# A change to a kernel

A Trainium2 kernel in Tile for eight cores. Each change is traced through the code before it is run; then its result is given, and at the end why.

## The inputs

From the reference program:

~~~python
D_MODEL = 1024
BATCH = 1
SEQ = 256
DEPTH = 1
CTX_LEN = 256
GRID_W = 64
N_MOD = 6
EPS = 1e-6
A_HEADS = 8
A_HEAD_DIM = 128
A_WIDTH = A_HEADS * A_HEAD_DIM
A_CHUNK = 64
B_GROUPS = 8
B_GROUP_DIM = 128
B_WIDTH = B_GROUPS * B_GROUP_DIM
B_CHUNK = 128
B_ROWS_PER_CHUNK = B_CHUNK // GRID_W
N_EXPERTS = 32
TOP_K = 4
D_EXPERT = 1024
SWIGLU_LIMIT = 7.0
SWIGLU_ALPHA = 1.702
MOE_BLOCK = 256
SPLITS = (A_WIDTH, A_WIDTH, A_WIDTH, A_WIDTH, A_WIDTH, B_WIDTH, B_WIDTH, D_MODEL, D_MODEL)
IN_WIDTH = 5 * A_WIDTH + 2 * B_WIDTH + 2 * D_MODEL
kernel_name = "hybrid_hgrn2_chunkmlp_moe_dit_block"
_drawn_inputs = setup_float32
def setup_float32(seed: int = 0) -> dict:
    key = jax.random.key(0)
    ks = jax.random.split(key, 24)
    nrm = lambda k, shape, s: s * jax.random.normal(k, shape, jnp.float32)
    L, E, F = DEPTH, N_EXPERTS, D_EXPERT
    return {
        'x': nrm(ks[0], (BATCH, SEQ, D_MODEL), 1.0),
        'c': nrm(ks[1], (BATCH, D_MODEL), 1.0),
        'ctx': nrm(ks[2], (BATCH, CTX_LEN, D_MODEL), 1.0),
        'c_ctx': nrm(ks[3], (D_MODEL,), 1.0),
        'norm1_g': 1.0 + nrm(ks[4], (L, D_MODEL), 0.02),
        'norm2_g': 1.0 + nrm(ks[5], (L, D_MODEL), 0.02),
        'w_mod': nrm(ks[6], (L, D_MODEL, N_MOD * D_MODEL), 0.5 * D_MODEL ** -0.5),
        'b_mod': nrm(ks[7], (L, N_MOD * D_MODEL), 0.02),
        'w_in': nrm(ks[8], (L, D_MODEL, IN_WIDTH), D_MODEL ** -0.5),
        'lb_fwd': nrm(ks[9], (L + 1, A_WIDTH), 0.1),
        'lb_bwd': nrm(ks[10], (L + 1, A_WIDTH), 0.1),
        'gnorm_g': 1.0 + nrm(ks[11], (L, A_HEAD_DIM), 0.02),
        'w_s': nrm(ks[12], (L, B_GROUPS, B_CHUNK, B_CHUNK), B_CHUNK ** -0.5),
        'b_s': nrm(ks[13], (L, B_GROUPS, B_CHUNK), 0.02),
        'w_branch_a': nrm(ks[14], (L, A_WIDTH, D_MODEL), A_WIDTH ** -0.5),
        'w_branch_b': nrm(ks[15], (L, B_WIDTH, D_MODEL), B_WIDTH ** -0.5),
        'w_out': nrm(ks[16], (L, D_MODEL, D_MODEL), D_MODEL ** -0.5),
        'w_router': nrm(ks[17], (L, D_MODEL, E), D_MODEL ** -0.5),
        'b_router': nrm(ks[18], (L, E), 0.01),
        'w1': nrm(ks[19], (L, E, D_MODEL, 2 * F), D_MODEL ** -0.5),
        'b1': nrm(ks[20], (L, E, 2 * F), 0.02),
        'w2': nrm(ks[21], (L, E, F, D_MODEL), F ** -0.5),
        'b2': nrm(ks[22], (L, E, D_MODEL), 0.02),
        'final_g': 1.0 + nrm(ks[23], (D_MODEL,), 0.02),
    }
def setup_float32(seed=0):
    import zlib
    import numpy as np
    out = dict(_drawn_inputs(seed))
    spreads = {}
    factors = {'ctx': 8.0,
     'c_ctx': 8.0,
     'norm1_g': 7.722,
     'norm2_g': 15.235,
     'lb_fwd': 8.0,
     'lb_bwd': 8.0,
     'gnorm_g': 8.0,
     'b_s': 8.0,
     'b_router': 38.012,
     'b1': 30.936,
     'b2': 64.0,
     'final_g': 8.121}
    for name, (base, spread) in spreads.items():
        noise = np.random.default_rng([zlib.crc32(name.encode()), seed]).standard_normal(out[name].shape)
        drawn = base * np.exp(spread * noise) if base else spread * noise
        out[name] = __import__('jax').numpy.asarray(drawn.astype(out[name].dtype))
    for name, factor in factors.items():
        out[name] = (out[name] * factor).astype(out[name].dtype)
    return out
def setup_inputs():
    return {k: jnp.asarray(v).astype(jnp.bfloat16) for k, v in setup_float32(0).items()}
~~~

## The kernel

This version passes the check below. Parts that the changes do not touch are left out, as marked.

~~~python
from concourse import mybir
import concourse.bass as bass
from concourse.kernels.custom_comms.mesh import (
    tile_mesh_einops_device,
)
BF = mybir.dt.bfloat16
F32 = mybir.dt.float32
I32 = mybir.dt.int32
U32 = mybir.dt.uint32
A = mybir.ActivationFunctionType
OP = mybir.AluOpType
AX = mybir.AxisListType
GROUPS = [list(range(8))]
C8 = ("core_a", "core_b", "hbm")
EPS = 1e-6
CAP = 64
DED = 12
NB = (9, 3, 3)
SEQ = [(e, j) for e in range(2) for j in range(12)] + [(e, j) for h in (range(8), range(8, 12)) for e in (2, 3) for j in h]
QO = (0, 2, 1, 3)
def input_shard_spec():
    return {
# ... lines 23 to 37 left out
def kernel(tc, ins, outs):
    nc = tc.nc
    V, S, T, G, SY = nc.vector, nc.scalar, nc.tensor, nc.gpsimd, nc.sync
    out = outs[0]
    SYNC = mybir.DependencyInfo(mybir.DependencyClass.Sync, mybir.DependencyReason.DATA)
    def gather(dst, src, pat, stream=None):
        tile_mesh_einops_device(tc, dst, src, repeat=pat, replica_groups=GROUPS, stream=stream)
    def rsq(dst, src, eps):
        G.tensor_scalar(dst, src, eps, None, OP.add)
        return G.tensor_tensor(dst, dst, negh[:, 0:dst.shape[1]], OP.pow)
    pid_v = nc.vector.partition_id()
    with tc.sbuf_pool(name="const", bufs=1) as cp, tc.sbuf_pool(name="wt", bufs=DED) as wp, tc.sbuf_pool(name="early", bufs=1) as pe:
        xg = cp.tile([128, 8, 194], F32, name="xg")
        with tc.sbuf_pool(name="ph1", bufs=1) as p1, tc.psum_pool(name="ps1", bufs=7) as pp1:
            def bank(dt=F32, shape=(128, 512), name="bk"):
                return pp1.tile(list(shape), dt, name=name, tag="bk")
            xt = pe.tile([128, 4, 1024], BF, name="xt", tag="E2")
            SY.dma_start(out=xt[:, 0:2], in_=ins["x"][0].rearrange("(t p) d -> p t d", p=128))
            SY.dma_start(out=xt[:, 2:4], in_=ins["ctx"][0].rearrange("(t p) d -> p t d", p=128))
            rows = p1.tile([16, 128], BF, name="rows")
            SY.dma_start(out=rows[0:8, :], in_=ins["c"][0].rearrange("(k p) -> k p", p=128))
            SY.dma_start(out=rows[8:16, :], in_=ins["c_ctx"].rearrange("(k p) -> k p", p=128))
            wm = pe.tile([128, 8, 768], BF, name="wm", tag="E1")
# ... lines 61 to 63 left out
            bm = p1.tile([6, 128], BF, name="bm")
            rowb = p1.tile([21, 128], BF, name="rowb")
# ... lines 66 to 68 left out
            wr = p1.tile([128, 32], BF, name="wr")
            SY.dma_start(out=wr[:], in_=ins["w_router"][0])
            pid_sp = nc.sync.partition_id()
            wi = pe.tile([128, 9, 8, 128], BF, name="wi", tag="E4")
            winv = ins["w_in"][0].rearrange("(k p) (s h c) -> p k s h c", p=128, s=9, h=8)
            ORDER = [6, 5, 2, 3, 0, 1, 4, 7, 8]
# ... lines 75 to 78 left out
            ws = p1.tile([128, 128], BF, name="ws")
            late += [SY.dma_start(out=ws[:], in_=ins["w_s"][0, 0])]
            bsr = p1.tile([1, 128], BF, name="bsr")
            late += [SY.dma_start(out=bsr[:], in_=ins["b_s"][0])]
            wbb = p1.tile([128, 8, 128], BF, name="wbb")
            late += [SY.dma_start(out=wbb[:], in_=ins["w_branch_b"][0].rearrange("(k p) c -> p k c", p=128))]
            wba = p1.tile([128, 8, 128], BF, name="wba")
            late += [SY.dma_start(out=wba[:], in_=ins["w_branch_a"][0].rearrange("(k p) c -> p k c", p=128))]
            xs = p1.tile([128, 2, 128], BF, name="xs")
            wo = p1.tile([128, 8, 128], BF, name="wo")
            late += [SY.dma_start(out=wo[:], in_=ins["w_out"][0].rearrange("(k p) c -> p k c", p=128))]
            brt = cp.tile([128, 32], BF, name="brt")
            late += [SY.dma_start(out=brt[:], in_=ins["b_router"][:, :].broadcast_to([128, 32]))]
            b1t = cp.tile([4, 2048], BF, name="b1t")
            late += [SY.dma_start(out=b1t[:], in_=ins["b1"][0])]
            b2t = cp.tile([4, 1024], BF, name="b2t")
            late += [SY.dma_start(out=b2t[:], in_=ins["b2"][0])]
            fgr = cp.tile([128, 256], BF, name="fgr")
            late += [SY.dma_start(out=fgr[64 * b:64 * b + 64], in_=ins["final_g"].rearrange("(a b n) -> b a n", a=2, b=2)[b].unsqueeze(1).broadcast_to([2, 32, 256])) for b in range(2)]
            pieces = {}
            def after(dma, *prods):
                for p in prods:
                    tc.add_manual_dep(dma.ins, p.ins.name, SYNC, reason="exchange first")
            dead = []
            def load(n, prods=()):
                e, j = SEQ[n]
                if DED <= n < DED + 13:
                    if not dead:
                        tag, cnt = (("E1", 3), ("E3", 4), ("E4", 4), ("E2", 2))[(DED, DED + 3, DED + 7, DED + 11).index(n)]
                        big = pe.tile([128, cnt, 2048], BF, name="w" + tag, tag=tag)
                        dead.extend(big[:, m] for m in range(cnt))
                    tile = dead.pop(0)
                else:
                    tile = wp.tile([128, 2048], BF, name="wt", tag="wt")[:]
# ... lines 113 to 125 left out
            idb = cp.tile([128, 128], BF, name="idb")
            V.memset(idb[:], 1.0)
            G.affine_select(out=idb[:], in_=idb[:], pattern=[[-1, 128]], compare_op=OP.is_equal, fill=0.0, base=0, channel_multiplier=1)
            idf = p1.tile([128, 128], F32, name="idf")
            V.memset(idf[:], 1.0)
            G.affine_select(out=idf[:], in_=idf[:], pattern=[[-1, 128]], compare_op=OP.is_equal, fill=0.0, base=0, channel_multiplier=1)
            onesb = cp.tile([128, 128], BF, name="onesb")
            V.memset(onesb[:], 1.0)
            onesm = cp.tile([128, 128], BF, name="onesm")
            V.memset(onesm[:], 1.0 / 128)
            negh = cp.tile([128, 2], F32, name="negh")
            V.memset(negh[:], -0.5)
            epst = cp.tile([128, 1], F32, name="epst")
            V.memset(epst[:], EPS)
            onesf = cp.tile([128, 128], F32, name="onesf")
            V.memset(onesf[:], 1.0)
            sel6 = p1.tile([6, 6, 2, 2], BF, name="sel6")
# ... lines 143 to 145 left out
            mF = p1.tile([128, 64], I32, name="mF")
            mB = p1.tile([128, 64], I32, name="mB")
# ... lines 148 to 152 left out
            with tc.manual_schedule(engines={mybir.EngineType.Activation, mybir.EngineType.PE, mybir.EngineType.DVE}):
# ... lines 154 to 157 left out
                pr = bank(BF, (128, 16), "pr")
                T.transpose(pr[:], rows[:], idb[0:16, 0:16])
                ssq = p1.tile([128, 4], F32, name="ssq")
                rs1 = p1.tile([128, 4], F32, name="rs1")
                junk = p1.tile([128, 1024], BF, name="junk", tag="T4")
                junk2 = p1.tile([128, 1024], BF, name="junk2", tag="DE")
                xn = pe.tile([128, 4, 1024], F32, name="xn", tag="E3")
                def scale(t):
                    V.tensor_scalar(xn[:, t], xt[:, t], rs1[:, t:t + 1], None, OP.mult)
                def sumsq(t, eng):
                    if eng is S:
                        S.activation(junk[:], xt[:, t], A.Square, scale=1.0 / 32, accum_out=ssq[:, t:t + 1])
                    else:
                        V.tensor_tensor_reduce(junk2[:], xt[:, t], xt[:, t], 1.0 / 1024, 0.0, OP.mult, OP.add, ssq[:, t:t + 1])
                ccol = p1.tile([128, 16], F32, name="ccol")
                csg = p1.tile([128, 16], F32, name="csg")
                sc = p1.tile([128, 2, 2, 8], BF, name="sc")
# ... lines 175 to 185 left out
                for t in range(3):
                    scale(t)
                def later(inst):
                    after(inst, nrm)
                triu = cp.tile([128, 128], BF, name="triu")
                later(G.memset(triu[:], 1.0))
                later(G.affine_select(out=triu[:], in_=triu[:], pattern=[[1, 128]], compare_op=OP.is_ge, fill=0.0, base=0, channel_multiplier=-1))
                sel4 = cp.tile([4, 4, CAP], BF, name="sel4")
                later(G.memset(sel4[:], 1.0))
                later(G.affine_select(out=sel4[:], in_=sel4[:], pattern=[[-1, 4], [0, CAP]], compare_op=OP.is_equal, fill=0.0, base=0, channel_multiplier=1))
                iot = cp.tile([128, CAP], F32, name="iot")
                later(G.iota(out=iot[:], pattern=[[1, CAP]], base=1, channel_multiplier=0, allow_small_or_imprecise_dtypes=True))
                ioe = cp.tile([128, 32], F32, name="ioe")
                later(G.iota(out=ioe[:], pattern=[[1, 32]], base=0, channel_multiplier=0, allow_small_or_imprecise_dtypes=True))
                bq = cp.tile([128, 128], F32, name="bq")
# ... lines 201 to 203 left out
                SC = p1.tile([128, 2, 256], BF, name="SC")
                later(G.memset(SC[:], 0.0))
                kh = p1.tile([128, 2, 256], BF, name="kh")
                later(G.memset(kh[:], 0.0))
                Xc = p1.tile([128, 2, 2, 257], F32, name="Xc")
                later(G.memset(Xc[:, :, :, 0:1], 0.0))
                iop = cp.tile([128, 16], F32, name="iop")
                later(G.iota(out=iop[:], pattern=[[-1, 16]], base=0, channel_multiplier=1, allow_small_or_imprecise_dtypes=True))
                mk8 = cp.tile([128, 8, 128], BF, name="mk8")
                later(G.memset(mk8[:], 0.0))
                pt = {}
                def turn(k, ts):
                    if k not in pt:
                        pt[k] = bank(F32, (128, 512), "pt")
                    for t in ts:
                        T.transpose(pt[k][:, 128 * t:128 * t + 128], xn[:, t, 128 * k:128 * k + 128], idf[:])
# ... lines 220 to 222 left out
                for k in range(8):
                    if k == 6:
                        after(wil[2], mmk)
                    for j in range(6):
                        mmk = T.matmul(pm[:, j], wm[:, k, 128 * j:128 * j + 128], sc[:, :, :, k], start=(k == 0 and j == 0), stop=False, skip_group_check=True)
                T.matmul(pm[:], bm[:], sel6[:], start=False, stop=True, skip_group_check=True)
                msg1 = p1.tile([128, 12], F32, name="msg1")
                m1 = V.tensor_reduce(msg1[:].rearrange("p (j c) -> p j c", c=2), pm[:].rearrange("p j h c -> p j c h"), AX.X, OP.add)
                for i in wil[3:]:
                    after(i, m1)
                modg = cp.tile([128, 8, 12], F32, name="modg")
                gather(modg[:], msg1[:], "R p f -> S p R f", stream="m")
                prb = bank(BF, (128, 21), "prb")
                T.transpose(prb[:], rowb[:], idb[0:21, 0:21])
                cols = cp.tile([128, 21], F32, name="cols")
                V.tensor_copy(cols[:], prb[:])
# ... lines 239 to 242 left out
                dl = p1.tile([128, 2], F32, name="dl")
                V.tensor_tensor(dl[:], cols[:, 16:20:2], cols[:, 17:20:2], OP.subtract)
                lb = p1.tile([128, 2], F32, name="lb")
                olb = p1.tile([128, 2], F32, name="olb")
                nolb = p1.tile([128, 2], F32, name="nolb")
# ... lines 248 to 251 left out
                A1 = p1.tile([128, 2, 8], F32, name="A1")
                for c in range(2):
                    V.scalar_tensor_tensor(A1[:, c], mod[:, 8:16, c], 1.0, cols[:, 0:8], OP.add, OP.mult)
                A2 = cp.tile([128, 8], F32, name="A2")
                own = p1.tile([128, 3], F32, name="own")
                hT = pe.tile([128, 8, 512], BF, name="hT", tag="E2")
                def zA(s, n, ps=None):
                    ps = bank(F32, (128, n), "A")[:] if ps is None else ps
                    for k in range(8):
                        T.matmul(ps, wi[:, s, k], hT[:, k, 0:n], start=(k == 0), stop=(k == 7), skip_group_check=True)
                    return ps
                for k in range(8):
# ... lines 264 to 269 left out
                for k in range(8):
                    for t in range(2):
                        T.matmul(pv[:, t], hT[:, k, 128 * t:128 * t + 128], wi[:, 6, k], start=(k == 0 and t == 0), stop=(k == 7), skip_group_check=True)
                    T.matmul(pu_[:], wi[:, 5, k], hT[:, k, 0:256], start=(k == 0), stop=(k == 7), skip_group_check=True)
                er = p1.tile([128, 256], F32, name="er", tag="Ta")
                S.activation(er[:], pv[:].rearrange("p t c -> p (t c)"), A.Erf, scale=0.7071067811865476)
                eu = p1.tile([128, 256], F32, name="eu", tag="Tc")
                S.activation(eu[:], pu_[:], A.Erf, scale=0.7071067811865476)
                vg = p1.tile([128, 2, 128], F32, name="vg")
                V.scalar_tensor_tensor(vg[:].rearrange("p t c -> p (t c)"), er[:], 1.0, pv[:].rearrange("p t c -> p (t c)"), OP.add, OP.mult)
                msg2 = p1.tile([128, 12], F32, name="msg2")
# ... lines 281 to 287 left out
                stg = p1.tile([128, 8, 12], F32, name="stg")
                gather(stg[:], msg2[:], "R p f -> S p R f", stream="s")
                ug = p1.tile([128, 256], F32, name="ug")
# ... lines 291 to 295 left out
                wrs = p1.tile([128, 32], F32, name="wrs")
                V.tensor_scalar(wrs[:], wr[:], own[:, 1:2], None, OP.mult)
                wrf = p1.tile([128, 32], F32, name="wrf")
                V.tensor_copy(wrf[:], wr[:])
                s2b = p1.tile([128, 128], F32, name="s2b")
                V.tensor_scalar(s2b[:], onesf[:], own[:, 2:3], None, OP.mult)
                sg = p1.tile([128, 2, 512], F32, name="sg", tag="T4")
                kl = p1.tile([128, 2, 2, 512], F32, name="kl", tag="KL")
# ... lines 304 to 310 left out
                def sigm(name, ps):
                    u = p1.tile([128, 256], F32, name=name)
                    V.tensor_scalar(u[:], ps, -43.0, None, OP.max)
                    S.activation(u[:], u[:], A.Exp, scale=-1.0)
                    S.activation(u[:], u[:], A.Ln, bias=onesf[:, 0:1])
                    S.activation(u[:], u[:], A.Exp, scale=-1.0)
                    return u
                pzq = zA(0, 256)
                qq = sigm("qq", pzq)
                de = p1.tile([128, 4, 2, 256], F32, name="de", tag="DE")
# ... lines 321 to 325 left out
                g3 = p1.tile([128, 3, 2, 4], F32, name="g3")
                def scan(d, c):
                    V.tensor_tensor_scan(Xc[:, d, c, 1:257], onesf[:, 0:1].broadcast_to([128, 256]), lf[:, d, 256 * c:256 * c + 256], 0.0, OP.mult, OP.add)
                for d in range(2):
# ... lines 330 to 340 left out
                qs = p1.tile([128, 2, 256], BF, name="qs")
                ks = p1.tile([128, 2, 256], BF, name="ks")
                qb = p1.tile([128, 2, 256], BF, name="qb")
                ke = p1.tile([128, 2, 256], BF, name="ke")
                kd = p1.tile([128, 2, 256], BF, name="kd")
# ... lines 346 to 351 left out
                for t in range(4):
                    for k in range(8):
                        T.matmul(pvt[:, t], hT[:, k, 128 * t:128 * t + 128], wi[:, 1, k], start=(k == 0 and t == 0), stop=(k == 7), skip_group_check=True)
                vt = p1.tile([128, 4, 128], BF, name="vt")
                S.copy(vt[:], pvt[:])
                pzo = zA(4, 256)
                pzg = pp1.tile([128, 2, 256], F32, name="pzg", tag="gate", bufs=1)
                for i in range(2):
                    for k in range(8):
                        T.matmul(pzg[:, i], wi[:, 7 + i, k], hT[:, k, 0:256], start=(i == 0 and k == 0), stop=(k == 7), skip_group_check=True)
                pw = bank(BF, (128, 128), "pw")
                T.transpose(pw[:], ws[:], idb[:])
                wsT = p1.tile([128, 128], BF, name="wsT")
                V.tensor_copy(wsT[:], pw[:])
                mv = p1.tile([128, 2, 2], F32, name="mv")
                rv = p1.tile([128, 2], F32, name="rv")
                vn = p1.tile([128, 2, 128], BF, name="vn")
# ... lines 369 to 375 left out
                kT = p1.tile([128, 8, 128], BF, name="kT")
                def turnk(h, src):
                    pk = bank(BF, (128, 4, 128), "pk")
                    for d in range(2):
                        for t in range(2):
                            T.transpose(pk[:, 2 * d + t], src[:, d, 128 * t:128 * t + 128], idb[:])
                    V.tensor_copy(kT[:, h:h + 4], pk[:])
                turnk(0, ke)
# ... lines 384 to 408 left out
                psb = bank(F32, (128, 288), "psb")
                T.matmul(psb[:, 256:288], s2b[:], wrf[:], start=True, stop=True, skip_group_check=True)
                for t in range(2):
                    V.tensor_scalar(vn[:, t], vg[:, t], mv[:, t, 0:1], rv[:, t:t + 1], OP.subtract, OP.mult)
                    tt = slice(128 * t, 128 * t + 128)
                    T.matmul(psb[:, tt], vn[:, t], wsT[:], start=False, stop=False, skip_group_check=True)
                    T.matmul(psb[:, tt], onesb[0:1, :], bsr[:], start=False, stop=True, skip_group_check=True)
                turnk(4, kd)
                ps0 = bank(F32, (128, 2, 128), "ps0")
                for d in range(2):
                    for t in range(2):
                        T.matmul(ps0[:, d], kT[:, 4 + 2 * d + t], vt[:, 2 + t], start=(t == 0 and d == 0), stop=(t == 1), skip_group_check=True)
                St = p1.tile([128, 4, 2, 128], F32, name="St", tag="T4")
                Sp = p1.tile([128, 4, 2, 128], BF, name="Sp")
# ... lines 423 to 430 left out
                msgb = p1.tile([128, 160], F32, name="msgb")
                V.scalar_tensor_tensor(msgb[:, 0:128].bitcast(BF), ug[:], 0.5, psb[:, 0:256], OP.mult, OP.mult)
                V.tensor_copy(msgb[:, 128:160], psb[:, 256:288])
                ygb = p1.tile([128, 8, 160], F32, name="ygb")
                gather(ygb[:], msgb[:], "R p f -> S p R f", stream="b")
                po = bank(F32, (128, 256), "po")
                for n in range(4):
                    for d in range(2):
                        c = n if d == 0 else 3 - n
                        cc = slice(64 * c, 64 * c + 64)
                        T.matmul(po[:, cc], Sp[:, n, d], qb[:, d, cc], start=(n == 0 and d == 0), stop=False, skip_group_check=True)
                for t in range(2):
                    tt = slice(128 * t, 128 * t + 128)
                    for d in range(2):
                        T.matmul(po[:, tt], vt[:, t], SC[:, d, tt], start=False, stop=(d == 1), skip_group_check=True)
                osq = p1.tile([128, 256], BF, name="osq")
                S.activation(osq[:], po[:], A.Square)
                pq = bank(F32, (128, 256), "pq")
                T.matmul(pq[:], onesm[:], osq[:], start=True, stop=True)
                ro = p1.tile([128, 256], F32, name="ro")
# ... lines 451 to 453 left out
                msg3 = p1.tile([128, 256], BF, name="msg3")
                m3 = V.tensor_tensor(msg3[:], so[:], ro[:], OP.mult)
                yga = p1.tile([128, 8, 256], BF, name="yga")
# ... lines 457 to 461 left out
                gs = p1.tile([128, 2, 256], F32, name="gs")
# ... lines 463 to 465 left out
                for t in range(2):
                    T.transpose(px[:, 128 * t:128 * t + 128], xs[:, t], idb[:])
                xT = p1.tile([128, 256], F32, name="xT", tag="Ta")
                V.tensor_copy(xT[:], px[:])
# ... lines 470 to 478 left out
                msg4 = p1.tile([128, 256], BF, name="msg4")
                m4 = V.tensor_tensor(msg4[:], gs[:, 0], gs[:, 1], OP.add)
                mg = p1.tile([128, 8, 256], BF, name="mg")
# ... lines 482 to 485 left out
                pidf = cp.tile([128, 1], F32, name="pidf")
# ... lines 487 to 491 left out
                sw = cp.tile([128, 225], BF, name="sw")
                V.memset(sw[:], 0.0)
                with nc.allow_low_precision("zeros and ones"):
                    V.tensor_reduce(sw[:, 97:128:2], idb[:].rearrange("k (a c) -> k c a", a=8), AX.X, OP.add)
                cb = cp.tile([128, 32], F32, name="cb")
                V.tensor_reduce(cb[:], ygb[:, :, 128:160].rearrange("p r n -> p n r"), AX.X, OP.add)
# ... lines 498 to 501 left out
                xN = p1.tile([128, 2, 128], F32, name="xN", tag="Tb")
                xNb = p1.tile([128, 2, 128], BF, name="xNb")
                xq = p1.tile([128, 2, 128], BF, name="xq")
                msg5 = p1.tile([128, 194], F32, name="msg5")
# ... lines 506 to 508 left out
                for t in range(2):
# ... lines 510 to 512 left out
                    T.matmul(pst[:, 33 * t:33 * t + 32], xN[:, t], wrs[:], start=True, stop=True)
                    T.transpose(pxn[:, t], xNb[:, t], idb[:])
                    T.matmul(pst[:, 33 * t + 32:33 * t + 33], xq[:, t], onesb[:, 0:1], start=True, stop=True)
                m5a = V.tensor_copy(msg5[:, 0:128].bitcast(BF), pxn[:].rearrange("p t d -> p (t d)"))
                m5 = S.copy(msg5[:, 128:194], pst[:])
                gather(xg[:], msg5[:], "R p f -> S p R f", stream="x")
                g2r = cp.tile([128, 1024], F32, name="g2r")
                dg = p1.tile([128, 8, 128], BF, name="dg")
                dh = p1.tile([128, 8, 128], BF, name="dh")
                g2h = p1.tile([128, 8], BF, name="g2h")
# ... lines 523 to 525 left out
                for h in range(2):
                    pg = bank(F32, (128, 4, 128), "pg")
                    for k in range(4):
                        T.matmul(pg[:, k], dg[:, 4 * h + k], idb[:], start=True, stop=False)
                        T.matmul(pg[:, k], dh[:, 4 * h + k], idb[:], start=False, stop=True)
                    S.copy(g2r[:, 512 * h:512 * h + 512], pg[:].rearrange("p k n -> p (k n)"))
            while nxt < DED + 13:
                load(nxt, (m5, m5a))
                nxt += 1
        with tc.sbuf_pool(name="ph2", bufs=1) as p2, tc.psum_pool(name="ps2", bufs=1) as pp2:
            def bank2(dt=F32, shape=(128, 512), name="b2", tag="Y"):
                return pp2.tile(list(shape), dt, name=name, tag=tag, bufs=2)
            xgb = xg[:].rearrange("p r f -> p (r f)").bitcast(BF).rearrange("p (r f) -> p r f", r=8)
            wd = bank2(F32, (128, 512), "wd", "B")
            for _ in range(6):
                T.matmul(wd[:], idb[:], mk8[:, 0:4], start=True, stop=True)
            ss = p2.tile([128, 2], F32, name="ss")
            V.tensor_reduce(ss[:], xg[:, :, 160:194:33].rearrange("p r n -> p n r"), AX.X, OP.add)
            rs2 = p2.tile([128, 2], F32, name="rs2")
            S.activation(rs2[:], ss[:], A.Ln, bias=epst[:])
            S.activation(rs2[:], rs2[:], A.Exp, scale=-0.5)
            st = p2.tile([128, 66], F32, name="st")
            V.tensor_reduce(st[:], xg[:, :, 128:194].rearrange("p r n -> p n r"), AX.X, OP.add)
            xnb = p2.tile([128, 2, 8, 128], BF, name="xnb")
            for t in range(2):
                S.activation(xnb[:, t], xgb[:, :, 128 * t:128 * t + 128], A.Copy, scale=rs2[:, t:t + 1])
            lg = p2.tile([128, 2, 32], F32, name="lg")
            m8 = p2.tile([128, 2, 8], F32, name="m8")
            ix = p2.tile([128, 2, 8], U32, name="ix")
# ... lines 555 to 560 left out
            hit = p2.tile([128, 2, 4, 4], F32, name="hit")
            own4 = ioe[:, bass.ds(pid_v * 4, 4)].unsqueeze(1).unsqueeze(3).broadcast_to([128, 2, 4, 4])
            V.tensor_tensor(hit[:], own4, ix[:, :, 0:4].unsqueeze(2).broadcast_to([128, 2, 4, 4]), OP.is_equal)
            mo = p2.tile([128, 2, 4], F32, name="mo")
            V.tensor_reduce(mo[:], hit[:], AX.X, OP.add)
            mob = p2.tile([128, 2, 4], BF, name="mob")
            V.tensor_copy(mob[:], mo[:])
            prk = bank2(F32, (128, 2, 4), "prk", "A")
            T.matmul(prk[:, 0], triu[:], mob[:, 0], start=True, stop=True)
            T.matmul(prk[:, 1], onesb[:], mob[:, 0], start=False, stop=False, skip_group_check=True)
            T.matmul(prk[:, 1], triu[:], mob[:, 1], start=False, stop=True, skip_group_check=True)
            sl = p2.tile([128, 2, 4], F32, name="sl")
            V.tensor_tensor(sl[:], prk[:], mo[:], OP.mult)
            OH = [p2.tile([128, 2, 2, CAP], BF, name="OH%d" % q) for q in range(2)]
            hg = [p2.tile([128, 8, 2, CAP], BF, name="hg%d" % q) for q in range(2)]
            def slots(q):
                V.tensor_tensor(OH[q][:], iot[:].unsqueeze(1).unsqueeze(1).broadcast_to([128, 2, 2, CAP]), sl[:, :, 2 * q:2 * q + 2].unsqueeze(3).broadcast_to([128, 2, 2, CAP]), OP.is_equal)
            def tokens(q):
                for k in range(8):
                    pgt = bank2(F32, (128, 2 * CAP), "pgt", "YBC"[k % 3] if q == 0 else "YC"[k % 2])
                    for t in range(2):
                        T.matmul(pgt[:], xnb[:, t, k], OH[q][:, t].rearrange("p e s -> p (e s)"), start=(t == 0), stop=(t == 1))
                    dst = hg[q][:, k].rearrange("p e s -> p (e s)")
                    if k % 2 or q:
                        V.tensor_scalar(dst, pgt[:], A2[:, k:k + 1], mod[:, 24 + k, 0:1], OP.mult, OP.add)
                    else:
                        S.activation(dst, pgt[:], A.Identity, scale=A2[:, k:k + 1], bias=mod[:, 24 + k, 0:1])
            slots(0)
            tokens(0)
            slots(1)
            nm = p2.tile([128, 2], F32, name="nm")
            V.tensor_scalar(nm[:], m8[:, :, 0], -1.0, None, OP.mult)
            ex = p2.tile([128, 2, 4], F32, name="ex")
            sm = p2.tile([128, 2], F32, name="sm")
            for t in range(2):
                S.activation(ex[:, t], m8[:, t, 0:4], A.Exp, bias=nm[:, t:t + 1], accum_out=sm[:, t:t + 1])
            V.reciprocal(sm[:], sm[:])
            wo_ = p2.tile([128, 2, 4], F32, name="wo_")
            V.tensor_tensor(hit[:], hit[:], ex[:].unsqueeze(2).broadcast_to([128, 2, 4, 4]), OP.mult)
            V.tensor_reduce(wo_[:], hit[:], AX.X, OP.add)
            V.tensor_tensor(wo_[:], wo_[:], sm[:].unsqueeze(2).broadcast_to([128, 2, 4]), OP.mult)
            OW = [p2.tile([128, 2, 2, CAP], BF, name="OW%d" % q) for q in range(2)]
            cw = [p2.tile([128, 2, 128], BF, name="cw%d" % q) for q in range(2)]
            def weights(q):
                G.tensor_tensor(OW[q][:], OH[q][:], wo_[:, :, 2 * q:2 * q + 2].unsqueeze(3).broadcast_to([128, 2, 2, CAP]), OP.mult)
                pwt = bank2(BF, (128, 2, 128), "pwt", "C")
                for t in range(2):
                    T.transpose(pwt[:, t], OW[q][:, t].rearrange("p e s -> p (e s)"), idb[:])
                V.tensor_copy(cw[q][:], pwt[:])
            over = p2.tile([128, 2, 4], F32, name="over")
            V.scalar_tensor_tensor(over[:], sl[:], float(CAP), wo_[:], OP.is_gt, OP.mult)
            pcn = bank2(F32, (128, 4), "pcn", "C")
            for t in range(2):
                T.matmul(pcn[:], onesb[:], mob[:, t], start=(t == 0), stop=(t == 1))
            cnt = p2.tile([128, 1], I32, name="cnt")
            V.tensor_reduce(cnt[:], pcn[:], AX.X, OP.max)
            with tc.manual_schedule(engines={mybir.EngineType.Activation}):
                ysb = [p2.tile([128, 1024], BF, name="ysb%d" % q) for q in range(2)]
                def overflow():
                    big = [pe.tile([128, c, 2048], BF, name="o" + g, tag=g) for g, c in (("E1", 3), ("E3", 4), ("E4", 4), ("E2", 2))]
                    ow = [b[:, m] for b, c in zip(big, (3, 4, 4, 2)) for m in range(c)]
                    id3 = p2.tile([128, 3, 128], BF, name="id3")
                    V.memset(id3[:], 0.0)
                    V.tensor_copy(id3[:, 1], idb[:])
                    with tc.For_i(0, 4) as e:
                        for j in range(12):
                            if j < 8:
                                G.dma_start(out=ow[j], in_=ins["w1"][0, bass.ds(e, 1)].rearrange("o (k p) f -> p k (o f)", p=128)[:, j])
                            else:
                                G.dma_start(out=ow[j].rearrange("p (a f) -> p a f", a=8), in_=ins["w2"][0, bass.ds(e, 1)].rearrange("o (k p) f -> p k (o f)", p=128)[:, :, 256 * QO[j - 8]:256 * QO[j - 8] + 256])
                        es = p2.tile([4, 128], BF, name="es")
                        V.tensor_copy(es[:], sel4[:, bass.ds(e, 1), 0:1].rearrange("p a b -> p (a b)").broadcast_to([4, 128]))
                        ove = p2.tile([128, 2], F32, name="ove")
                        V.tensor_copy(ove[:].unsqueeze(2), over[:, :, bass.ds(e, 1)])
                        with tc.For_i(0, 2) as t:
                            ov_ = p2.tile([128, 1], F32, name="ov_", bufs=1)
                            V.tensor_copy(ov_[:], ove[:, bass.ds(t, 1)])
                            xd = p2.tile([128, 8, 128], BF, name="xd", bufs=1)
                            V.tensor_copy(xd[:].unsqueeze(1), xnb[:, bass.ds(t, 1)])
                            ids = p2.tile([128, 2, 128], BF, name="ids", bufs=1)
                            V.tensor_copy(ids[:, 0:1], id3[:, bass.ds(1 - t, 1)])
                            V.tensor_copy(ids[:, 1:2], id3[:, bass.ds(2 - t, 1)])
                            hd = p2.tile([128, 8, 128], BF, name="hd", bufs=1)
                            ph = bank2(BF, (128, 8, 128), "ph")
                            for k in range(8):
                                T.transpose(ph[:, k], xd[:, k], idb[:])
                            for k in range(8):
                                V.tensor_scalar(hd[:, k], ph[:, k], A2[:, k:k + 1], mod[:, 24 + k, 0:1], OP.mult, OP.add)
                            ad = p2.tile([128, 1024], BF, name="ad", bufs=1)
                            at = p2.tile([128, 8, 128], BF, name="at", bufs=1)
                            for f in range(2):
                                pzd = [bank2(F32, (128, 512), "pd%d" % i) for i in range(2)]
                                for i in range(2):
                                    ff = slice(1024 * i + 512 * f, 1024 * i + 512 * f + 512)
                                    T.matmul(pzd[i][:], es[:], b1t[:, ff], start=True, stop=False)
                                    for k in range(8):
                                        T.matmul(pzd[i][:], hd[:, k], ow[k][:, ff], start=False, stop=(k == 7))
                                gd = p2.tile([128, 512], F32, name="gd", bufs=1)
                                sd = p2.tile([128, 512], F32, name="sd", bufs=1)
                                V.tensor_scalar(gd[:], pzd[0][:], 7.0, None, OP.min)
                                S.activation(sd[:], gd[:], A.Sigmoid, scale=1.702)
                                V.tensor_tensor(gd[:], gd[:], sd[:], OP.mult)
                                V.tensor_scalar(sd[:], pzd[1][:], 7.0, -7.0, OP.min, OP.max)
                                V.scalar_tensor_tensor(ad[:, 512 * f:512 * f + 512], sd[:], 1.0, gd[:], OP.add, OP.mult)
                            pat = bank2(BF, (128, 8, 128), "pat")
                            for j in range(8):
                                T.transpose(pat[:, j], ad[:, 128 * j:128 * j + 128], idb[:])
                            V.tensor_copy(at[:], pat[:])
                            for m in range(4):
                                mm = slice(256 * m, 256 * m + 256)
                                pyd = bank2(F32, (128, 256), "pyd")
                                T.matmul(pyd[:], es[:], b2t[:, mm], start=True, stop=False)
                                for j in range(8):
                                    T.matmul(pyd[:], at[:, j], ow[8 + QO[m]].rearrange("p (a f) -> p a f", a=8)[:, j], start=False, stop=(j == 7))
                                yd = p2.tile([128, 256], BF, name="yd", bufs=1)
                                V.scalar_tensor_tensor(yd[:], pyd[:], ov_[:], g2r[:, mm], OP.mult, OP.mult)
                                for u in range(2):
                                    T.matmul(acc[u][m // 2][:, 256 * (m % 2):256 * (m % 2) + 256], ids[:, u], yd[:], start=False, stop=True, skip_group_check=True)
                def y(py, ac, e, m, js=range(8)):
                    r = slice(64 * (e % 2), 64 * (e % 2) + 64)
                    pym = py[m // 2][r, 256 * (m % 2):256 * (m % 2) + 256]
                    w = pieces[e, 8 + QO[m]].rearrange("p (a f) -> p a f", a=8)
                    for j in js:
                        T.matmul(pym, ac[j // 4][:, j % 4], w[:, j], start=False, stop=(j == 7), skip_group_check=True)
                def ybias(py, e, m, first):
                    r = slice(64 * (e % 2), 64 * (e % 2) + 64)
                    T.matmul(py[m // 2][r, 256 * (m % 2):256 * (m % 2) + 256], sel4[:, e], b2t[:, 256 * m:256 * m + 256], start=first, stop=False, skip_group_check=True)
                def ysc(py, e, m):
                    r = slice(64 * (e % 2), 64 * (e % 2) + 64)
                    mm = slice(256 * m, 256 * m + 256)
                    V.tensor_tensor(ysb[e // 2][r, mm], py[m // 2][r, 256 * (m % 2):256 * (m % 2) + 256], g2r[r, mm], OP.mult)
                def comb(e, m):
                    q = e // 2
                    for t in range(2):
                        T.matmul(acc[t][m // 2][:, 256 * (m % 2):256 * (m % 2) + 256], cw[q][:, t], ysb[q][:, 256 * m:256 * m + 256], start=(q == 0 and m % 2 == 0), stop=(q == 1), skip_group_check=True)
                def z(zb, e, ks=range(-1, 8)):
                    for k in ks:
                        for f in range(16):
                            dst = zb[f // 8][:, f % 8]
                            if k < 0:
                                T.matmul(dst, b1t[:, 128 * f:128 * f + 128], sel4[:, e], start=(f % 8 == 0), stop=False, skip_group_check=True)
                            else:
                                T.matmul(dst, pieces[e, k][:, 128 * f:128 * f + 128], hg[e // 2][:, k, e % 2], start=False, stop=(k == 7), skip_group_check=True)
                def act(zb):
                    ac = [p2.tile([128, 4, CAP], BF, name="ac%d" % f, bufs=2) for f in range(2)]
                    hv = [slice(4 * f, 4 * f + 4) for f in range(2)]
                    gt, sgm, li = (p2.tile([128, 8, CAP], F32, name=n, bufs=2) for n in ("gt", "sgm", "li"))
                    for v in hv:
                        V.tensor_scalar(gt[:, v], zb[0][:, v], 7.0, None, OP.min)
                        S.activation(sgm[:, v], gt[:, v], A.Sigmoid, scale=1.702)
                        if v is hv[0]:
                            V.tensor_scalar(li[:, v], zb[1][:, v], 7.0, -7.0, OP.min, OP.max)
                    V.scalar_tensor_tensor(li[:, hv[0]], li[:, hv[0]], 1.0, gt[:, hv[0]], OP.add, OP.mult)
                    V.tensor_scalar(li[:, hv[1]], zb[1][:, hv[1]], 7.0, -7.0, OP.min, OP.max)
                    V.tensor_tensor(ac[0][:], li[:, hv[0]], sgm[:, hv[0]], OP.mult)
                    V.scalar_tensor_tensor(li[:, hv[1]], li[:, hv[1]], 1.0, gt[:, hv[1]], OP.add, OP.mult)
                    V.tensor_tensor(ac[1][:], li[:, hv[1]], sgm[:, hv[1]], OP.mult)
                    return ac
                def zz(e, tag):
                    zb = [bank2(F32, (128, 8, CAP), n, tag) for n in ("zg", "zl")]
                    z(zb, e)
                    return act(zb)
                def yy(e, ac, idle=0):
                    r = slice(64 * (e % 2), 64 * (e % 2) + 64)
                    py = [bank2(F32, (128, 512), "py%d" % h) for h in range(2)]
                    for h in range(2):
                        T.matmul(py[h][r], sel4[:, e], b2t[:, 512 * h:512 * h + 512], start=True, stop=False, skip_group_check=True)
                    for j in range(8):
                        w = pieces[e, 8 + j // 2].rearrange("p (a f) -> p a f", a=2)
                        for h in range(2):
                            T.matmul(py[h][r], ac[j // 4][:, j % 4], w[:, j % 2, 512 * h:512 * h + 512], start=False, stop=(j == 7), skip_group_check=True)
                        if idle and j % 2 and j < 7:
                            keep(idle)
                    for h in range(2):
                        hh = slice(512 * h, 512 * h + 512)
                        V.tensor_tensor(ysb[e // 2][r, hh], py[h][r], g2r[r, hh], OP.mult)
                tokens(1)
                ac0 = zz(0, "A")
                weights(0)
                weights(1)
                ac1 = zz(1, "B")
                yy(0, ac0)
                while nxt < 37:
                    load(nxt)
                    nxt += 1
                ac2 = zz(2, "A")
                while nxt < 44:
                    load(nxt)
                    nxt += 1
                acc = [[bank2(F32, (128, 512), "acc%d%d" % (t, h), "BC"[t]) for h in range(2)] for t in range(2)]
                yy(1, ac1)
            with tc.manual_schedule(engines={mybir.EngineType.Activation, mybir.EngineType.PE, mybir.EngineType.DVE}):
                zb = [bank2(F32, (128, 8, CAP), n, "A") for n in ("zg", "zl")]
                z(zb, 3, range(-1, 2))
                for h in range(2):
                    for t in range(2):
                        T.matmul(acc[t][h][:], cw[0][:, t], ysb[0][:, 512 * h:512 * h + 512], start=True, stop=False, skip_group_check=True)
                z(zb, 3, range(2, 8))
                while nxt < 48:
                    load(nxt)
                    nxt += 1
                most = nc.values_load(cnt[0:1, 0:1], min_val=0, max_val=256)
                with tc.If(most > CAP):
                    overflow()
                ac = act(zb)
                S.preload_act_table_set("natural_log_exp_and_others")
                wd = bank2(F32, (128, 512), "wd", "A")
                def keep(n):
                    for _ in range(n):
                        T.matmul(wd[:], idb[:], xnb[:, 0, 0:4], start=True, stop=True, skip_group_check=True)
                yy(2, ac2, 1)
                py = [bank2(F32, (128, 512), "py%d" % h) for h in range(2)]
                for m in range(4):
                    ybias(py, 3, m, m % 2 == 0)
                rx = [p2.tile([128, 2, 256], BF, name="rx%d" % m) for m in range(4)]
                def put(m):
                    half = slice(256 * (m % 2), 256 * (m % 2) + 256)
                    msg6 = p2.tile([128, 2, 256], BF, name="msg6%d" % m)
                    for t in range(2):
                        (V.tensor_copy, S.copy)[t](msg6[:, t], acc[t][m // 2][:, half])
                    tile_mesh_einops_device(tc, rx[m][:], msg6[:], rearrange="R (S p) t n -> S (R p) t n", replica_groups=GROUPS, stream="r%d" % m)
                pz = bank2(F32, (128, 256), "pz", "A")
                for i, m in enumerate(QO + (None,)):
                    if m is not None:
                        y(py, ac, 3, m)
                        ysc(py, 3, m)
                    if i > 0:
                        comb(3, QO[i - 1])
                        put(QO[i - 1])
                for t in range(2):
                    for q in range(4):
                        T.matmul(pz[:], mk8[:, 4 * t + q], xgb[:, 2 * q:2 * q + 2, 128 * t:128 * t + 128], start=(t == 0 and q == 0), stop=False)
                for i, m in enumerate(QO):
                    for t in range(2):
                        w = 97 - 32 * QO[m] - t
                        T.matmul(pz[:], sw[:, w:w + 128], rx[m][:, t], start=False, stop=(i == 3 and t == 1))
                fsq = p2.tile([128, 256], F32, name="fsq")
                fss = p2.tile([128, 1], F32, name="fss")
                S.activation(fsq[:], pz[:], A.Square, scale=1.0 / 32, accum_out=fss[:])
                red = p2.tile([128, 256], F32, name="red")
                V.tensor_tensor(red[:], pz[:], fgr[:], OP.mult)
                pf = bank2(F32, (128, 1), "pf", "A")
                T.matmul(pf[:], bq[:], fss[:], start=True, stop=True)
                rf = p2.tile([128, 1], F32, name="rf")
                S.activation(rf[:], pf[:], A.Ln, bias=epst[:])
                S.activation(rf[:], rf[:], A.Exp, scale=-0.5)
                ov = out[0].rearrange("(R tl) (a b n) -> b a tl R n", R=8, a=2, b=2)
                res = p2.tile([128, 256], BF, name="res")
                V.tensor_scalar(res[:, 0:128], red[:, 0:128], rf[:], None, OP.mult)
                S.activation(res[:, 128:256], red[:, 128:256], A.Copy, scale=rf[:])
                fin = p2.tile([128, 8, 256], BF, name="fin")
                for g in range(2):
                    for a in range(2):
                        gg = slice(64 * g + 32 * a, 64 * g + 32 * a + 32)
                        gather(fin[gg], res[gg], "R p f -> S p R f", stream="f%d%d" % (g, a))
                        (SY, S)[a].dma_start(out=ov[g, a], in_=fin[gg])
~~~

## The check

Each version is built for the chip and then run in the instruction-level simulator with its race detector on. The run must end, and the outputs must be finite and agree with the reference within bounds. A version can fail by a data race, a semaphore race, a deadlock, NaN or inf, wrong values, a read of memory that it has not written, or a refusal by the build. The simulator fills memory that was never written with NaN and refuses most reads of bytes that still belong to an earlier tile. Tile gives a tile its slot at its first write; tiles of one tag take their slots in the order in which the code first writes them, while other ready work may be reordered; a deadlock over slots is found when the kernel is built.

## Change 1, to the kernel above

~~~diff
--- before.py
+++ after.py
@@ -720,7 +720,7 @@
                     zb = [bank2(F32, (128, 8, CAP), n, tag) for n in ("zg", "zl")]
                     z(zb, e)
                     return act(zb)
-                def yy(e, ac, idle=0):
+                def yy(e, ac, between=None):
                     r = slice(64 * (e % 2), 64 * (e % 2) + 64)
                     py = [bank2(F32, (128, 512), "py%d" % h) for h in range(2)]
                     for h in range(2):
@@ -729,8 +729,8 @@
                         w = pieces[e, 8 + j // 2].rearrange("p (a f) -> p a f", a=2)
                         for h in range(2):
                             T.matmul(py[h][r], ac[j // 4][:, j % 4], w[:, j % 2, 512 * h:512 * h + 512], start=False, stop=(j == 7), skip_group_check=True)
-                        if idle and j % 2 and j < 7:
-                            keep(idle)
+                        if between:
+                            between(j)
                     for h in range(2):
                         hh = slice(512 * h, 512 * h + 512)
                         V.tensor_tensor(ysb[e // 2][r, hh], py[h][r], g2r[r, hh], OP.mult)
@@ -764,14 +764,12 @@
                     overflow()
                 ac = act(zb)
                 S.preload_act_table_set("natural_log_exp_and_others")
-                wd = bank2(F32, (128, 512), "wd", "A")
-                def keep(n):
-                    for _ in range(n):
-                        T.matmul(wd[:], idb[:], xnb[:, 0, 0:4], start=True, stop=True, skip_group_check=True)
-                yy(2, ac2, 1)
-                py = [bank2(F32, (128, 512), "py%d" % h) for h in range(2)]
-                for m in range(4):
-                    ybias(py, 3, m, m % 2 == 0)
+                py = [bank2(F32, (128, 512), n, "A") for n in ("zg", "zl")]
+                def between(j):
+                    if j in (3, 5):
+                        for m in ((0, 1), (2, 3))[j // 2 - 1]:
+                            ybias(py, 3, m, m % 2 == 0)
+                yy(2, ac2, between)
                 rx = [p2.tile([128, 2, 256], BF, name="rx%d" % m) for m in range(4)]
                 def put(m):
                     half = slice(256 * (m % 2), 256 * (m % 2) + 256)
@@ -779,7 +777,7 @@
                     for t in range(2):
                         (V.tensor_copy, S.copy)[t](msg6[:, t], acc[t][m // 2][:, half])
                     tile_mesh_einops_device(tc, rx[m][:], msg6[:], rearrange="R (S p) t n -> S (R p) t n", replica_groups=GROUPS, stream="r%d" % m)
-                pz = bank2(F32, (128, 256), "pz", "A")
+                pz = bank2(F32, (128, 256), "pz", "py0")
                 for i, m in enumerate(QO + (None,)):
                     if m is not None:
                         y(py, ac, 3, m)
@@ -799,7 +797,7 @@
                 S.activation(fsq[:], pz[:], A.Square, scale=1.0 / 32, accum_out=fss[:])
                 red = p2.tile([128, 256], F32, name="red")
                 V.tensor_tensor(red[:], pz[:], fgr[:], OP.mult)
-                pf = bank2(F32, (128, 1), "pf", "A")
+                pf = bank2(F32, (128, 1), "pf", "py1")
                 T.matmul(pf[:], bq[:], fss[:], start=True, stop=True)
                 rf = p2.tile([128, 1], F32, name="rf")
                 S.activation(rf[:], pf[:], A.Ln, bias=epst[:])
~~~

### Trace

1. The diff, hunk by hunk.
 - Hunk 1: `yy` takes `between=None` in place of `idle=0`. No buffer is touched.
 - Hunk 2: inside the `j` loop, `keep(idle)` becomes `between(j)`, called for every `j` when given.
 - Hunk 3: tile `wd` (tag "A") and `keep` go. The outer `py` pair moves from tag "Y" to tag "A" under names "zg" and "zl". A function `between(j)` issues the four `ybias` matmuls at j = 3 and j = 5. `yy(2, ac2, between)` replaces `yy(2, ac2, 1)`.
 - Hunk 4: `pz` gets fourth argument "py0" instead of "A".
 - Hunk 5: `pf` gets fourth argument "py1" instead of "A".

2. Hunks 1 and 2, the callers. `yy(0, ac0)` and `yy(1, ac1)` pass no third argument, so `between` is None and `if between:` skips. Only `yy(2, ...)` passes a function. Inside `yy`, `py` is a local list; `between` reads the outer `py`, bound before `yy(2, ac2, between)` runs. The two lists do not mix. `keep` has no printed caller left, so its removal leaves no dangling name.

3. Hunk 3, the index arithmetic. `((0, 1), (2, 3))[j // 2 - 1]`: at j = 0 the test `j in (3, 5)` fails; at j = 3, 3 // 2 - 1 = 0 gives m = 0, 1; at j = 5, 5 // 2 - 1 = 1 gives m = 2, 3; at j = 7 nothing. So each m is issued once: m = 0 with `first` true on `py[0]`, m = 1 false on `py[0]`, m = 2 true on `py[1]`, m = 3 false on `py[1]`. That is the same set and order as the removed loop.

4. Are the accumulate bits right when these four land between matmuls of expert 2? Expert 3 gives `r = slice(64, 128)`, quadrants 2 and 3, of the outer `py` banks (tag "A"). Expert 2 gives `r = slice(0, 64)` of the local `py` banks (tag "Y"). They are different banks. The Trainium skill's page on PSUM says that a first matmul clears bits only over its own 2 KiB bank and the quadrants it writes, so the open groups of expert 2 keep their bits. Within `py[0]`, m = 0 clears the bank for quadrants 2 and 3 and writes columns 0 to 255; m = 1 finds columns 256 to 511 clear and overwrites. Later `y(py, ac, 3, m)` accumulates. The values stand.

5. Do the tag "A" slots free in time? Writers of tag "A" in code order near here: `zg`, `zl` of `ac2 = zz(2, "A")`, then `zb` for expert 3, then the new `py` pair. The pair takes the two slots of `zb`, whose last readers are the `zb[0]` and `zb[1]` reads in `act(zb)`, on VectorE, written before `yy(2, ...)`. PE therefore meets waits at j = 3 and j = 5 for VectorE to finish those reads. Does VectorE need anything from PE after those points? `act(zb)` needs `z(zb, 3, ...)` and, for the slots of its `ac0` and `ac1`, the matmuls of `yy(1, ac1)`, all issued earlier on PE. `ysc` for expert 2 follows `act(zb)` on VectorE. No cycle forms. The old `wd` demanded an "A" slot at the same stage, so removing it drops only its own hold on that slot; no other wait is attached to it, as nothing read `wd`.

6. Operands of the moved matmuls: `sel4[:, e]` is 4 partitions by CAP = 64, `b2t` 4 by 256, both written in phase 1. Output is fp32 in PSUM, 64 partitions from 64. They are unchanged in form from the removed loop.

7. Hunks 4 and 5: what does the string "py0" select? The helper reads `def bank2(dt=F32, shape=(128, 512), name="b2", tag="Y")` and ends `return pp2.tile(list(shape), dt, name=name, tag=tag, bufs=2)`. The fourth positional argument is the tag. In `bank2(F32, (128, 512), "py%d" % h)` the string is the third argument, the name, and the tag is the default "Y". So no earlier tile has the tag "py0" or "py1". The new calls do not reuse the banks of the tiles named py0 and py1; each opens a new tag in `pp2`.

8. Does the new tag fit? The pool is `tc.psum_pool(name="ps2", bufs=1)`, but `bank2` passes `bufs=2` to every tile. Tags in the printed code before the change:
 - "Y": `pgt`, `py`, and the tiles of `overflow` (`ph`, `pd0`, `pd1`, `pat`, `pyd`). 2 slots.
 - "A": `prk`, `zg`, `zl`. 2 slots.
 - "B": `wd` of the opening, `pgt`, `zz(1, "B")`, `acc` of t = 0. 2 slots.
 - "C": `pgt`, `pwt`, `pcn`, `acc` of t = 1. 2 slots.
 PSUM tiles are padded to one bank. The widest tiles are [128, 512] fp32 = 2,048 bytes, exactly one bank, so the four tags take 4 × 2 = 8 banks = 16,384 bytes per partition.

9. The Trainium skill's PSUM page gives 8 banks of 2 KiB per partition, 16 KiB in all. After the change, tag "py0" holds `pz`, [128, 256] fp32 = 1,024 bytes, padded to 2,048, with two slots: 2 banks. Tag "py1" holds `pf`, [128, 1] fp32 = 4 bytes, padded to 2,048, with two slots: 2 more. The total is 12 banks, 24,576 bytes against 16,384. Even with a single slot each it would be 10 banks.

10. Could other memory be released to make room? Pool `ps1` is closed before `ps2` opens (`with tc.sbuf_pool(name="ph1"...), tc.psum_pool(name="ps1", bufs=7)` ends with the `load` loop), and it too used all eight: 7 slots of "bk" plus one "gate". The four tags of `ps2` live as long as the pool, and here a tag's slots are shared only among tiles of that tag. The left-out lines of phase 2 could add tags but not remove any of the printed four. So nothing lets "py0" borrow the "Y" banks.

11. Would the failure instead show as a slot deadlock? A deadlock needs a tag whose slots exist but are not given back. Here the slots of two tags cannot be placed in the eight banks at all, which is a lack of space in the pool.

12. Weighing. The moved `ybias` matmuls and the retagged `py` pair hold up: bits, banks, order and waits close in steps 3 to 6. The retagging of `pz` and `pf` asks for four more banks in a PSUM already full at eight, on every schedule and before anything executes. The forecast is that the build refuses the kernel for want of PSUM space.

Verdict before the run: the build refuses it (chance of passing: 4 in 100).

### Result

The version was refused by the build.

~~~text
ValueError: Not enough space for pool "ps2" with 24 kb per partition, max_allocated=0 in MemoryType.PSUM. There was 8 banks left
Pool allocated at kernel.py:593
~~~

## Trying a fix

Steps 7 to 9 found it: the message's 24 kb for "ps2" are step 9's 12 banks, against its "8 banks left". Both new tags must go. The default tag "Y" gives `pz` and `pf` the banks of expert 2's `py0` and `py1`, which the strings seem meant to name.

~~~diff
--- before.py
+++ after.py
@@ -778,5 +778,5 @@
                         (V.tensor_copy, S.copy)[t](msg6[:, t], acc[t][m // 2][:, half])
                     tile_mesh_einops_device(tc, rx[m][:], msg6[:], rearrange="R (S p) t n -> S (R p) t n", replica_groups=GROUPS, stream="r%d" % m)
-                pz = bank2(F32, (128, 256), "pz", "py0")
+                pz = bank2(F32, (128, 256), "pz")
                 for i, m in enumerate(QO + (None,)):
                     if m is not None:
@@ -798,5 +798,5 @@
                 red = p2.tile([128, 256], F32, name="red")
                 V.tensor_tensor(red[:], pz[:], fgr[:], OP.mult)
-                pf = bank2(F32, (128, 1), "pf", "py1")
+                pf = bank2(F32, (128, 1), "pf")
                 T.matmul(pf[:], bq[:], fss[:], start=True, stop=True)
                 rf = p2.tile([128, 1], F32, name="rf")
~~~

Tags Y, A, B and C again need 8 banks, 16 kb. The new risk is slot order on "Y": expert 2's `py` pair, then `pz`, then `pf`. VectorE reads that pair at the end of `yy(2, ac2, between)`, before the work that feeds `pz`, so no wait cycle forms. The pair on "A" waits only for `act(zb)`. A fault hidden behind the refusal, around the interleaved `ybias` matmuls, remains a small possibility. Chance of passing: 92 in 100.

The patched version passed the check.

The run confirms that with `pz` and `pf` on "Y" the pool fits and that, on the paths it executed, no race, deadlock or wrong value was hidden behind the refusal; the patched version was not run on a chip. The patch cures the fault. The moved `ybias` matmuls and the "A" pair stay, and `pz` and `pf` still leave tag "A", as the change set out. The two edits were tested only together.

## Why change 1 failed

The rule is that each distinct tag opens its own slots, and that a tile's name opens none where a tag is passed with it. Here the tag is always passed, by the helper `bank2(dt=F32, shape=(128, 512), name="b2", tag="Y")`, whose fourth argument is the tag and which passes `bufs=2`. The Trainium skill's page on PSUM gives the limit of 8 banks. Before the change `pz` and `pf` passed "A", a tag that already had its two slots.

On a chip. The build refuses this version, so no program exists and nothing reaches a chip.

The trace in hindsight. The forecast was right, and steps 7 to 9 decided it. Step 5 is false in "`ysc` for expert 2": `ysc` is called only as `ysc(py, 3, m)`, and expert 2 is scaled inside `yy` by `V.tensor_tensor(ysb[e // 2][r, hh], py[h][r], g2r[r, hh], OP.mult)`. The order it argues on VectorE is unaffected. Step 8's list for tag "A" is incomplete: before the change the second `wd`, `pz` and `pf` also used it. They open no further tag, so its count of eight banks stands. Step 10 left open whether left-out phase 2 lines add tags; the size in the message settles that they add none. The patched version keeps the moved `ybias` matmuls and the "A" `py` pair, so its check bears out the conclusions of steps 3 to 6.

To carry over. When a change retags a PSUM tile, check whether the string is an existing tag or only a tile's name, then add up, over the tags of the open PSUM pools, each tag's `bufs` times the banks of its largest tile, and compare the sum with the 8 banks.
